# A change to a kernel

A Trainium2 kernel in Tile. Each change is traced through the code before it is run; then its result is given, and at the end why.

## The inputs

From the reference program:

~~~python
D_MODEL = 2048
BATCH = 1
SEQ = 256
DEPTH = 1
DEC_BATCH = 8
DEC_SEQ = 8
PAST_LEN = 1024
PAGE_SIZE = 128
D_CONV = D_MODEL // 2
CONV_WIDTH = 3
HEAD_DIM = 64
N_HEADS = (D_MODEL // 2) // HEAD_DIM
N_KV_HEADS = N_HEADS // 4
GROUP = N_HEADS // N_KV_HEADS
D_ATTN = N_HEADS * HEAD_DIM
D_KV = N_KV_HEADS * HEAD_DIM
WINDOW = 128
NUM_BUCKETS = 32
MAX_DISTANCE = 128
D_FF = -(-8 * D_MODEL // (3 * 256)) * 256
EPS = 1e-6
SPLIT_SIZES = (D_CONV, D_CONV, D_CONV, D_ATTN, D_KV, D_KV, D_MODEL, D_MODEL)
D_IN_PROJ = 3 * D_CONV + D_ATTN + 2 * D_KV + 2 * D_MODEL
kernel_name = 'hybrid_shortconv_swa_sink_decoder_step'
_drawn_inputs = setup_inputs
def setup_inputs(seed: int = 0) -> dict:
    key = jax.random.key(seed)
    ks = jax.random.split(key, 20)
    f32 = jnp.float32
    wc = min(WINDOW, PAST_LEN)
    def nrm(k, shape, scale):
        return jax.random.normal(k, shape, f32) * scale
    return {
        'x_prompt': nrm(ks[0], (BATCH, SEQ, D_MODEL), 1.0),
        'x_sample': nrm(ks[1], (DEC_BATCH, DEC_SEQ, D_MODEL), 1.0),
        'cache_k': nrm(ks[2], (DEPTH, DEC_BATCH, wc, N_KV_HEADS, HEAD_DIM), 1.0),
        'cache_v': nrm(ks[3], (DEPTH, DEC_BATCH, wc, N_KV_HEADS, HEAD_DIM), 1.0),
        'state_conv': nrm(ks[4], (DEPTH, DEC_BATCH, CONV_WIDTH - 1, D_CONV), 1.0),
        'rel_bias': nrm(ks[5], (NUM_BUCKETS, N_HEADS), 0.5),
        'w_in': nrm(ks[6], (DEPTH, D_MODEL, D_IN_PROJ), D_MODEL ** -0.5),
        'w_conv': nrm(ks[7], (DEPTH, CONV_WIDTH, D_CONV), CONV_WIDTH ** -0.5),
        'w_conv_out': nrm(ks[8], (DEPTH, D_CONV, D_MODEL), D_CONV ** -0.5),
        'sinks': nrm(ks[9], (DEPTH, N_HEADS), 0.5),
        'w_attn_out': nrm(ks[10], (DEPTH, D_ATTN, D_MODEL), D_ATTN ** -0.5),
        'w_o': nrm(ks[11], (DEPTH, D_MODEL, D_MODEL), D_MODEL ** -0.5),
        'g_mix': 1.0 + nrm(ks[12], (DEPTH, D_MODEL), 0.02),
        'g_ffn': 1.0 + nrm(ks[13], (DEPTH, D_MODEL), 0.02),
        'w_gate': nrm(ks[14], (DEPTH, D_MODEL, D_FF), D_MODEL ** -0.5),
        'w_up': nrm(ks[15], (DEPTH, D_MODEL, D_FF), D_MODEL ** -0.5),
        'w_down': nrm(ks[16], (DEPTH, D_FF, D_MODEL), D_FF ** -0.5),
        'g_final': 1.0 + nrm(ks[17], (D_MODEL,), 0.02),
    }
def setup_inputs(seed=0):
    import zlib
    import numpy as np
    out = dict(_drawn_inputs(seed))
    spreads = {}
    factors = {'sinks': 8.0, 'g_ffn': 4.149, 'g_final': 2.825}
    for name, (base, spread) in spreads.items():
        noise = np.random.default_rng([zlib.crc32(name.encode()), seed]).standard_normal(out[name].shape)
        drawn = base * np.exp(spread * noise) if base else spread * noise
        out[name] = __import__('jax').numpy.asarray(drawn.astype(out[name].dtype))
    for name, factor in factors.items():
        out[name] = (out[name] * factor).astype(out[name].dtype)
    return out
~~~

## The kernel

This version passes the check below. Parts that the changes do not touch are left out, as marked.

~~~python
import math
from contextlib import ExitStack
import concourse.bass as bass
import concourse.tile as tile
from concourse import mybir
from concourse._compat import with_exitstack
F32 = mybir.dt.float32
F32R = mybir.dt.float32r
AF = mybir.ActivationFunctionType
ALU = mybir.AluOpType
AX = mybir.AxisListType
PSUM = bass.MemoryType.PSUM
D = 2048
TP, NB, TS = 256, 8, 8
T = TP + NB * TS
DC = 1024
NH, NKV, HD, GRP = 16, 4, 64, 4
DKV = NKV * HD
WIN = 128
NBK = 32
B = 32
FF = 5632
EPS = 1e-6
NEG = -1.0e30
P = 128
KC = D // P
CW = 256
KT = 4
O_B, O_C, O_H, O_Q = 0, DC, 2 * DC, 3 * DC
O_GC = O_Q + NH * HD
O_GA = O_GC + D
EL = 384
VX = 16 + KC * T
LAG = 3
VW = 16
E0 = D - 512
TR = T - P
TM = T + TR
XB = [1] * 4 + [2] * 6
TOK = [(0, 128), (128, 128), (256, 64)]
@with_exitstack
def hybrid_layer(ctx: ExitStack, tc: tile.TileContext, a: dict, o: list):
# ... lines 43 to 47 left out
    cst = ctx.enter_context(tc.tile_pool(name="cst", bufs=1))
    wp = ctx.enter_context(tc.tile_pool(name="wp", bufs=3))
    wk = ctx.enter_context(tc.tile_pool(name="wk", bufs=2))
    acc = ctx.enter_context(tc.tile_pool(name="acc", bufs=4, space=PSUM))
    aux_p = ExitStack()
    aux = [aux_p.enter_context(tc.tile_pool(name="aux", bufs=4, space=PSUM))]
    dr = ctx.enter_context(tc.tile_pool(name="dr", bufs=1, space=bass.MemoryType.DRAM))
    def ps_acc(name):
        return acc.tile([P, 512], F32, tag="acc", name=name)
    def ps_aux(name):
        return aux[0].tile([P, 512], F32, tag="aux", name=name)
    uid = [0]
    def u(s):
        uid[0] += 1
        return f"{s}_{uid[0]}"
    def after(*marks):
        es = ExitStack()
        for m in marks:
            es.enter_context(tc.issue_after(m.ins))
        return es
    UL = TP + 2 + NB * (TS + 2)
    def tmp(tag, name):
        return wk.tile([P, UL], F32, tag=tag, name=u(name))
    def raw_tile():
        return wp.tile([P, KT, CW], F32, tag="wraw", name=u("wraw"), bufs=4)
    def halves_of(ap):
        return ap.rearrange("p (two i) -> p two i", two=2)
    def pairs_of(ap):
        return ap.rearrange("p (i two) -> p two i", two=2)
    def moving(ap):
        return ap.rearrange("p (two i) -> p i two", two=2)
    def moving_blocks(ap):
        return ap.rearrange("p (b two i) -> p b i two", two=2, i=64)
    def blocks_of(ap):
        return ap.rearrange("p (b two i) -> p b two i", two=2, i=64)
    def taken_blocks(ap):
        return ap.rearrange("p (b i two) -> p b two i", two=2, i=64)
    def stored(ap):
        return ap.rearrange("p (m two j) -> p m two j", two=2, j=4)
    def taken(ap):
        return ap.rearrange("p (m j two) -> p m two j", two=2, j=4)
    def moving_eights(ap):
        return ap.rearrange("p (m two j) -> p m j two", two=2, j=4)
    def row_tiles(pool, names, n, tags=None):
        tiles = [pool.tile([P, n * T], F32R, tag=t, name=n_) for n_, t in zip(names, tags or names)]
        return [lambda k, t=t: t[:, k * T:(k + 1) * T] for t in tiles]
    def part_tiles():
        hi = wp.tile([P, KT, CW], F32R, tag="whi", name=u("whi"), bufs=3)
        lo = wp.tile([P, KT, CW], F32R, tag="wlo", name=u("wlo"), bufs=3)
        return hi, lo
    def split_to(hi, lo, src):
        last["hi"] = nc.scalar.activation(hi, src, AF.Copy)
        last["lo"] = nc.vector.tensor_sub(lo, src, hi.bitcast(F32))
    def load_cols(w, k0, n, c0, behind=()):
        raw = raw_tile()
        mark["load"] = nc.sync.dma_start(raw[:, :n, :], w[c0 // CW, :, k0:k0 + n, :])
        hi, lo = part_tiles()
        with after(*behind):
            split_to(hi[:, :n, :], lo[:, :n, :], raw[:, :n, :])
        return hi, lo
    mark = {}
    side_work = [None]
    pending = []
    last = {}
    def tick():
        if side_work[0] is not None:
            with after(*last.values()):
                next(side_work[0], None)
    def passes(order, end):
        seq, low = [], []
        for k, c in order:
            if end and low and low[-1][1] != c:
                seq, low = seq + low, []
            seq += [(k, c, 0), (k, c, 1)]
            low.append((k, c, 2))
            if len(low) > LAG:
                seq.append(low.pop(0))
        return seq + low
    def product(load, nk, xh, xl, name, tiles=None, loaded=None, moving=moving):
        ps = [ps_acc(u(name)) for _ in range(2)]
        k0 = 0
# ... lines 129 to 138 left out
                last["mm"] = nc.tensor.matmul(
                    ps[c][:, :T], w[:, k, c * P:(c + 1) * P], moving(x(kc)),
                    start=(kc == 0 and i == 0), stop=(kc == nk - 1 and i == 2),
                )
# ... lines 143 to 148 left out
    def split_row(hi, lo, src):
        hi, lo, src = halves_of(hi), halves_of(lo), pairs_of(src)
        last["hi"] = nc.scalar.activation(hi, src, AF.Copy)
        last["lo"] = nc.vector.tensor_sub(lo, src, hi.bitcast(F32))
    def over_partitions(out, src, hi, lo):
        nc.scalar.activation(halves_of(hi), pairs_of(src), AF.Copy)
        nc.vector.tensor_sub(halves_of(lo), pairs_of(src), halves_of(hi).bitcast(F32))
        return lambda: [
            nc.tensor.matmul(out, ones_r, moving(part), start=i == 0, stop=i == 1) for i, part in enumerate((hi, lo))
        ]
    def flip(ap):
        *rest, (step, n) = ap.ap
        return bass.AP(ap.tensor, ap.offset + (n - 1) * step, [*rest, (-step, n)])
    ident = cst.tile([P, P], F32, name="ident")
    ones = cst.tile([P, 1], F32, name="ones")
    ones_r = cst.tile([P, P], F32R, name="ones_r")
    nc.vector.memset(ones, 1.0)
    nc.vector.tensor_copy(ones_r, ones.to_broadcast([P, P]))
    st_sb = cst.tile([P, 8, 2 * NB], F32, name="st_sb")
    sink_bc = cst.tile([P, NH], F32, name="sink_bc")
    nsink = cst.tile([P, NH], F32, name="nsink")
    sink_s = cst.tile([P, 1], F32, name="sink_s")
    bias_s = cst.tile([P, WIN + TS], F32, name="bias_s")
    blk = cst.tile([64, NB], F32, name="blk")
    rb = cst.tile([P, T], F32, name="rb")
    rbsq = cst.tile([P, T], F32, name="rbsq")
    rbq = cst.tile([P, T], F32, name="rbq")
    def rstd_of(ss, shape, name, pool, out=None):
        v = pool.tile(shape, F32, tag=f"rs_v{shape[1]}", name=u(name))
        nc.vector.tensor_scalar(v, ss, 1.0 / D, EPS, op0=ALU.mult, op1=ALU.add)
        return inv_root(v, shape, name, pool, out)
    def inv_root(v, shape, name, pool, out=None):
        s = pool.tile(shape, F32, tag=f"rs_s{shape[1]}", name=u(name))
        r = pool.tile(shape, F32, tag=f"rs_r{shape[1]}", name=u(name))
        last["root"] = nc.scalar.activation(s, v, AF.Sqrt)
        nc.vector.reciprocal(r, s)
        nc.vector.scalar_tensor_tensor(s, r, -0.5, r, op0=ALU.mult, op1=ALU.mult)
        nc.vector.tensor_mul(s, s, v)
        out = r if out is None else out
        last["inv"] = nc.vector.scalar_tensor_tensor(out, s, 1.5, r, op0=ALU.add, op1=ALU.mult)
        return out
    def sum_root(ss, shape, name, pool):
        v, s, r = (pool.tile(shape, F32, name=name + x) for x in "vsr")
        nc.scalar.activation(r, ss, AF.Abs_reciprocal_sqrt, bias=eps, scale=1.0 / D)
        nc.scalar.activation(v, ss, AF.Identity, bias=eps, scale=1.0 / D)
        nc.vector.tensor_mul(s, r, r)
        nc.vector.tensor_mul(s, s, v)
        nc.vector.tensor_scalar(v, s, 0.375, -1.25, op0=ALU.mult, op1=ALU.add)
        nc.vector.tensor_mul(v, v, s)
        nc.vector.scalar_tensor_tensor(r, v, 1.875, r, op0=ALU.add, op1=ALU.mult)
        return r
    xp = ctx.enter_context(tc.tile_pool(name="xp", bufs=1))
    xh, xl = row_tiles(xp, ("xh_t", "xl_t"), KC, ("xh", "xl"))
    xv = xp.tile([P, VX + 56], F32, name="xv")
    g_mix, g_ffn, wcv, g_fin = xv[:, 0:VW], xv[:, VX:VX + 16], xv[:, VX + 16:VX + 40], xv[:, VX + 40:]
    hT = xv[:, VW:VX].rearrange("p (k t) -> p k t", k=KC)
    e_scr = dr.tile([NH, EL], F32, name="e_scr")
    def turned_rows(name, flipped, blocks, run):
        scr = dr.tile([blocks * B, 4 * run], F32, name=name)
        rows = scr.rearrange("(b i) (a x) -> a i b x", i=B, x=run)
        for a_ in range(4):
            nc.gpsimd.dma_start(rows[a_], flipped[a_ * B:(a_ + 1) * B].rearrange("p (b x) -> p b x", x=run))
        return scr
    def in_pair(c0, name, **kw):
        return product(lambda k0, n: load_cols(w_in, k0, n, c0), KC, xh, xl, name, **kw)
    zp = ExitStack()
    zz = zp.enter_context(tc.tile_pool(name="zz", bufs=1, side="right"))
    qs = zz.tile([P, 2, NB, GRP * TS], F32, name="qs")
    kT = zz.tile([P, 2, T], F32, name="kT")
    vT = zz.tile([P, 2, T], F32, name="vT")
    vn = [zz.tile([P, DKV], F32, name=f"vn{t}") for t in range(3)]
    xacc = zz.tile([P, T], F32, name="xacc")
    relT = zz.tile([NH, NBK], F32, name="relT")
    sp = ExitStack()
    st = sp.enter_context(tc.tile_pool(name="st", bufs=1))
    def x_load(i, eng=nc.sync):
        c0, c1 = (VW + sum(XB[:j]) * T if 0 < j < len(XB) else j and VX + 56 for j in (i, i + 1))
        return eng.dma_start(xv[:, c0:c1], a["x_v"][:, c0:c1])
    x_load(0)
    first_w = wp.tile([P, KT // 2, 2 * DKV], F32, tag="wraw", name="first_w", bufs=4)
# ... lines 229 to 231 left out
    first_root = st.tile([P, 1], F32, name="first_root")
# ... lines 233 to 241 left out
    def x_prep(kc):
        hi, lo, x, g = halves_of(xh(kc)), halves_of(xl(kc)), pairs_of(hT[:, kc, :]), g_mix[:, kc:kc + 1]
        if kc == 0:
            m1 = nc.vector.tensor_scalar(hi, x, g, None, op0=ALU.mult)
        else:
            m1 = nc.scalar.activation(hi, x, AF.Copy, scale=g)
        m2 = nc.vector.scalar_tensor_tensor(lo, x, g, hi.bitcast(F32), op0=ALU.mult, op1=ALU.subtract)
        mark[kc] = (m1, m2)
    CK = 2 * DKV
    pairs = {0: first_w}
    def load_kv(k0, n):
        if k0 - k0 % 2 not in pairs:
            pairs[k0] = wp.tile([P, KT // 2, CK], F32, tag="wraw", name=u("wraw"), bufs=4)
        raw = pairs[k0 - k0 % 2][:, k0 % 2:]
        if k0 == 0:
            with after(behind):
                nc.scalar.activation(first_root, ones, AF.Sqrt)
        else:
            nc.sync.dma_start(raw[:, :n, :], w_kv[0, :, k0:k0 + n, :])
        hi = wp.tile([P, KT // 2, CK], F32R, tag="whi", name=u("whi"), bufs=3)
        lo = wp.tile([P, KT // 2, CK], F32R, tag="wlo", name=u("wlo"), bufs=3)
        with after(*mark[k0]):
            if k0 == 0:
                for c0, c1 in ((0, P), (P, CW), (CW, CK)):
                    last["hi"] = nc.scalar.activation(hi[:, 0, c0:c1], raw[:, 0, c0:c1], AF.Copy)
                last["lo"] = nc.vector.tensor_sub(lo[:, 0, :], raw[:, 0, :], hi[:, 0, :].bitcast(F32))
            elif k0 == 4:
                for k in range(n):
                    split_to(hi[:, k, :], lo[:, k, :], raw[:, k, :])
            else:
                split_to(hi[:, :n, :], lo[:, :n, :], raw[:, :n, :])
        return hi, lo
    def kv_product(tiles, x_after):
        ps = [ps_acc(u("kv")) for _ in range(4)]
        k0 = 0
        x_prep(0)
        for i, n in enumerate(tiles):
            hi, lo = load_kv(k0, n)
            if i == 0:
                x_prep(1)
            for b in x_after.get(i, ()):
                x_load(b)
            order = [(k, c) for k in range(n) for c in range(4)]
            if k0 + n == KC:
                order.sort(key=lambda kc: kc[1])
            seq = passes(order, k0 + n == KC)
            if i == 0:
                seq.sort(key=lambda kcm: kcm[2])
            for k, c, m in seq:
                kc = k0 + k
                if k0 and (k, c, m) == (0, 3 if n > 1 else 1, 0) and k0 + n < KC:
                    for kk in range(tiles[i + 1]):
                        x_prep(k0 + n + kk)
                    tick()
                w, x = ((hi, xh), (hi, xl), (lo, xh))[m]
                last["mm"] = nc.tensor.matmul(
                    ps[c][:, :T], w[:, k, c * P:(c + 1) * P], moving(x(kc)),
                    start=(kc == 0 and m == 0), stop=(kc == KC - 1 and m == 2),
                )
            k0 += n
            if i == 0:
                tick()
        return ps
    sk = a["sinks"]
    gate = st.tile([P, 1], F32, name="gate")
    def small_loads():
        behind = nc.gpsimd.tensor_copy(gate, xh(7)[:, 0:1].bitcast(F32))
        with after(behind):
            nc.gpsimd.dma_start(relT, a["rel_bias"].rearrange("b h -> h b"))
            nc.gpsimd.dma_start(sink_bc, sk[0].partition_broadcast(P))
            nc.gpsimd.dma_start(sink_s, bass.AP(sk.tensor, sk.offset, [[1, NH], [0, TS], [1, 1]]))
            nc.gpsimd.dma_start(st_sb, a["state_t"])
            nc.gpsimd.dma_start(blk, a["c_block"])
    def squares(*chunks):
        for k in chunks:
            t = tmp("t" + "abcd"[k % 4], "sq")[:, :T] if k else xacc
            nc.scalar.activation(t, hT[:, k, :], AF.Square)
            if k:
                nc.vector.tensor_add(xacc, xacc, t)
    def start_rest():
        yield
        squares(0)
        yield
        squares(1)
        yield
        squares(2)
        yield
        squares(3)
        for k in range(4, 12, 2):
            yield
            if k == 6:
                small_loads()
            squares(k, k + 1)
    side_work[0] = start_rest()
    ps_kv = kv_product([1] * 4 + [2] * 6, {i: (i + 1,) for i in range(1, 9)})
    for _ in side_work[0]:
        pass
    for c in range(2):
        nc.scalar.activation(kT[:, c, :], ps_kv[c][:, :T], AF.Copy)
    for c in range(2):
        nc.scalar.activation(vT[:, c, :], ps_kv[2 + c][:, :T], AF.Copy)
    sp.close()
    class spare:
        @staticmethod
        def tile(shape, dtype, tag, name):
            return tmp({"v": "tb", "s": "tc", "r": "td"}[tag[3]], name)[:, :shape[1]]
    def first_norm():
        squares(12, 13, 14, 15)
        nc.vector.tensor_scalar(nsink, sink_bc, -1.0, None, op0=ALU.mult)
        e_sb = pr.tile([P, 2, 2 * WIN], F32, tag="w", name="e_sb", bufs=1).rearrange("p g k -> p (g k)")[:NH, :EL]
        nc.vector.memset(e_sb, NEG)
        prb = ps_aux("prb")
        sums = over_partitions(prb[:, :T], xacc, at_h(7), at_h(6))
        at, one_each = [_bucket(c) for c in range(WIN)], NBK // 2
        nc.gpsimd.tensor_copy(e_sb[:, WIN - 1:WIN - 1 + one_each], relT[:, :one_each])
        for b in range(one_each, NBK):
            c, n = WIN - 1 + at.index(b), at.count(b)
            nc.gpsimd.tensor_copy(e_sb[:, c:c + n], relT[:, b:b + 1].to_broadcast([NH, n]))
        yield
        sums()
        rstd_of(prb[:, :T], [P, T], "r1", spare, out=rb)
        nc.vector.tensor_scalar(rbq, rb, HD ** -0.5, None, op0=ALU.mult)
        for z in (vT, kT):
            for c in range(2):
                nc.vector.tensor_mul(z[:, c, :], z[:, c, :], rb)
        nc.vector.tensor_mul(rbsq, rb, rb)
        nc.gpsimd.dma_start(e_scr, e_sb)
        nc.gpsimd.dma_start(
            bias_s, bass.AP(e_scr.tensor, e_scr.offset + WIN - TS, [[EL, NH], [1, TS], [1, WIN + TS]])
        )
        yield
        yield
        yield
    yp = ExitStack()
    yy = yp.enter_context(tc.tile_pool(name="yy", bufs=1))
    cv_h, cv_l = row_tiles(yy, ("cv_h", "cv_l"), 8)
    at_row = 2 * T
    at_t = yy.tile([P, 8 * at_row], F32R, name="at_t")
    def at_h(ch):
        return at_t[:, ch * at_row:ch * at_row + T]
    def at_l(ch):
        return at_t[:, ch * at_row + T:(ch + 1) * at_row]
    g18 = yy.tile([P, 8, 2 + 2 * NB], F32, name="g18")
    pr_p = ExitStack()
    pr = pr_p.enter_context(tc.tile_pool(name="pr", bufs=1, side="right"))
    k2 = pr.tile([P, NKV, 2, TP], F32R, name="k2")
    k2h, k2l = k2[:, :, 0], k2[:, :, 1]
    def q2(ch, par):
        o = ch * at_row + par * TP
        return at_t[:, o:o + TP]
    def kv_turn(t):
        t0, tn = TOK[t]
        nb, zs = tn // B, (vT, kT)[:1 + (t > 0)]
        run = len(zs) * 2 * B
        flipped = pr.tile([P, 512], F32, tag="T", name=u("kvT"), bufs=3)[:, :nb * run]
        blocks = flipped.rearrange("p (b z c j) -> p z c b j", b=nb, c=2, j=B)
        for i, z in enumerate(zs):
            nc.vector.transpose(blocks[:, i], z[:, :, t0:t0 + tn].rearrange("p c (b i) -> p c b i", i=B))
        rows = pr.tile([P, 512], F32, tag="rows", name=u("rows"), bufs=3)[:tn, :4 * run]
        nc.gpsimd.dma_start(rows, turned_rows(f"kv_scr{t}", flipped, nb, run))
        return rows.rearrange("p (a z c j) -> p z a c j", a=4, c=2, j=B)
    def kv_natural(t, rows):
        t0, tn = TOK[t]
        def natural(out, z):
            nc.scalar.activation(out[:tn, :].rearrange("p (c a j) -> p a c j", c=2, j=B), rows[:, z], AF.Copy)
        natural(vn[t], 0)
        if t > 0:
            kn = pr.tile([P, 4, WIN], F32, tag="s", name=u("kn"), bufs=3).rearrange("p g k -> p (g k)")[:, :DKV]
# ... lines 410 to 418 left out
    def cache_shift():
        for b in range(0, NB, 2):
            for dst, src in ((nk_s, a["cache_k"]), (nv_s, a["cache_v"])):
                with after(mark["load"]):
                    nc.sync.dma_start(
                        dst[0, b:b + 2, 0:WIN - TS].rearrange("b t h d -> t b (h d)"),
                        src[0, b:b + 2, TS:WIN].rearrange("b t h d -> t b (h d)"),
                    )
                yield
    def bias_load(kv, gp):
        bias = pr.tile([P, 2, 2 * WIN], F32, tag="bias", name=u("bias"), bufs=2)
        nc.gpsimd.dma_start(
            bias,
            bass.AP(
                e_scr.tensor, e_scr.offset + (kv * GRP + gp * 2) * EL, [[1, P], [EL, 2], [1, 2 * WIN]]
            ),
        )
        return bias
    def prompt_scores(kv, gp, bias):
        j, par = kv // 2, kv % 2
        s = pr.tile([P, 4, WIN], F32, tag="s", name=u("s"), bufs=3)
# ... lines 440 to 451 left out
        w = pr.tile([P, 2, 2 * WIN], F32, tag="w", name=u("w"), bufs=1)
# ... lines 453 to 458 left out
    def prompt_softmax(kv, gp, s):
        h0 = kv * GRP + gp * 2
        mx = wk.tile([P, 2, 2], F32, tag="mx", name=u("mx"))
        den = wk.tile([P, 2, 2], F32, tag="den", name=u("den"))
        es = wk.tile([P, 2, 2], F32, tag="es", name=u("es"))
# ... lines 464 to 476 left out
    def prompt_norm(s, den, es):
        nc.vector.tensor_add(den, den, es)
        nc.vector.reciprocal(den, den)
        for n in range(4):
            nc.vector.tensor_scalar(s[:, n], s[:, n], den[:, n // 2, n % 2:n % 2 + 1], None, op0=ALU.mult)
    def prompt_turn(s):
        flipped = pr.tile([P, 4, 4, B], F32, tag="T", name=u("T"), bufs=3)
        nc.vector.transpose(flipped.rearrange("p b n j -> p n b j"), s.rearrange("p n (b i) -> p n b i", i=B))
        return turned_rows(u("p_scr"), flipped.rearrange("p b n j -> p (b n j)"), 4, 4 * B)
    def by_head(x):
        return x.rearrange("p a g j -> p g a j")
    def prompt_masked(sides, pt, side):
        late = by_head(pt[:, :, 2:4])
        for out, m in ((side, 0), (late, 1)):
            mask = sides[:, m].rearrange("p (a j) -> p a j", j=B).unsqueeze(1).to_broadcast([P, 2, 4, B])
            nc.vector.tensor_mul(out, late, mask)
    def prompt_pv(pts, side, vm):
        po = [ps_aux(u("po")) for _ in range(4)]
        def add(bank, kv, cols, w, x, start, stop):
            vals = slice(kv * HD, (kv + 1) * HD)
            out = po[bank][kv % 2 * 64:kv % 2 * 64 + 64, cols]
            nc.tensor.matmul(
                out.rearrange("p (g a j) -> p g a j", g=2, j=B), w[:, vals], x, start=start, stop=stop
            )
# ... lines 501 to 516 left out
    def to_rows(ch, n, t0, tn, src):
        rows = at_t.rearrange("p (c w) -> p c w", w=at_row)[:, ch:ch + n]
        dh, dl = (
            rows[:, :, o:o + tn].rearrange("p c (m two j) -> p c m two j", two=2, j=4) for o in (t0, T + t0)
        )
        two_to(dh, dl, src.rearrange("p (c m j two) -> p c m two j", c=n, two=2, j=4))
    def two_to(dh, dl, src):
        nc.scalar.activation(dh, src, AF.Copy)
        nc.vector.tensor_sub(dl, src, dh.bitcast(F32))
    units = [(j * 2 + par, gp) for j in range(2) for gp in range(2) for par in range(2)]
    def prompt_weights(scrs):
        bias, sc, sm = {}, {}, {}
        bias[0] = bias_load(*units[0])
# ... lines 530 to 540 left out
    def prompt_values(pv, scrs):
        sides = pv.tile([P, 2, WIN], F32, name="sides")
# ... lines 543 to 552 left out
        pts = [pv.tile([P, 2, 4, 4, B], F32, name=f"pT{kv}") for kv in range(NKV)]
        side = [pv.tile([P, 2, 2, 4, B], F32, name=f"side{kv}") for kv in range(NKV)]
        vm = [pv.tile([P, DKV], F32, name=f"vm{t}") for t in range(3)] + [vn[1]]
# ... lines 556 to 570 left out
    def sample_attention(sm):
        kf = sm.tile([P, NB, 2, W2], F32, tag="kf", name="kf")
        for h in range(0, NB, 2):
            nc.gpsimd.dma_start(kf[:, h:h + 2, :, 0:WIN], a["cache_kt"][:, h:h + 2])
        s = sm.tile([P, NB, W2], F32, name="s_s")
# ... lines 576 to 580 left out
        qo = sm.tile([P, 2, NB // 2, GRP * TS], F32, name="qo")
        for out, src in ((slice(0, 64), slice(64, P)), (slice(64, P), slice(0, 64))):
# ... lines 583 to 604 left out
        def vals(b):
            cv = sm.tile([P, DKV], F32, tag="ckv", name=u("cv"), bufs=8)
            nc.gpsimd.dma_start(cv, a["cache_v"][0, b].rearrange("t h d -> t (h d)"))
            return cv
        cvs = {b: vals(b) for b in range(NB)}
        mx = wk.tile([P, NB], F32, tag="smx", name="smx")
        den = wk.tile([P, NB], F32, tag="sden", name="sden")
        es = wk.tile([P, NB], F32, tag="ses", name="ses")
# ... lines 613 to 626 left out
        flipped = sm.tile([P, NB * W2], F32, tag="kf", name="sT")
# ... lines 628 to 632 left out
        ptw = sm.tile([P, NKV, NB, B], F32, tag="ptw", name="ptw")
# ... lines 634 to 636 left out
        pns = sm.tile([64, P], F32, name="pns")
# ... lines 638 to 642 left out
        ptn = sm.tile([64, NB, P], F32, tag="ptn", name="ptn")
# ... lines 644 to 649 left out
        so, half = [ps_aux(u("spo")) for _ in range(2)], NB // 2
        def add(b, kv, w, v, start, stop):
            nc.tensor.matmul(
                so[b // half][kv * B:(kv + 1) * B, b % half * HD:(b % half + 1) * HD], w, v[:, kv * HD:(kv + 1) * HD],
                start=start, stop=stop,
            )
# ... lines 656 to 664 left out
        flipped = sm.tile([P, NB, 2, B], F32, tag="kf", name="oT")
# ... lines 666 to 669 left out
        parts = [sm.tile([P, NB, 2, B], F32R, tag=t, name=n) for t, n in (("ptw", "oh"), ("ptn", "ol"))]
# ... lines 671 to 687 left out
    def keys_twice():
        for kv in range(NKV):
            j, r0 = kv // 2, kv % 2 * 64
            src = taken_blocks(kT[r0:r0 + 64, j, 0:TP])
            for o0 in (r0, 64 - r0):
                nc.scalar.activation(blocks_of(k2h[o0:o0 + 64, kv, :]), src, AF.Copy)
            for o0 in (r0, 64 - r0):
                nc.vector.tensor_sub(
                    blocks_of(k2l[o0:o0 + 64, kv, :]), src, blocks_of(k2h[r0:r0 + 64, kv, :]).bitcast(F32)
                )
            yield
    def kv_work():
        yield from first_norm()
        rows = []
        for t in range(3):
            rows.append(kv_turn(t))
            yield
        yield from keys_twice()
        for t in range(3):
            kv_natural(t, rows[t])
            yield
    def attention():
        scrs = []
        yield from prompt_weights(scrs)
        pr_p.close()
        with tc.tile_pool(name="pv", bufs=1, side="right") as pv:
            yield from prompt_values(pv, scrs)
        with tc.tile_pool(name="sm", bufs=1, side="right") as sm:
            yield from sample_attention(sm)
# ... lines 717 to 786 left out
    mm = mp_.enter_context(tc.tile_pool(name="mm", bufs=1, side="right"))
    m_h, m_l = row_tiles(mm, ("m_h", "m_l"), KC)
    def conv_state():
        nc.gpsimd.dma_start(ncv, g18)
        yield
        yield from cache_shift()
    side_work[0] = conv_state()
    for mp in range(8):
        c0 = mp * CW
# ... lines 796 to 818 left out
    hp = ctx.enter_context(tc.tile_pool(name="hp", bufs=1))
    hacc = hp.tile([P, T], F32, name="hacc")
    rb2 = hp.tile([P, T], F32, name="rb2")
    hh, hl = row_tiles(xp, ("hh_t", "hl_t"), KC, ("xh", "xl"))
    for mp in range(8):
        c0 = mp * CW
# ... lines 825 to 842 left out
    aux[0] = ctx.enter_context(tc.tile_pool(name="aux2", bufs=3, space=PSUM))
    row_p = ctx.enter_context(tc.tile_pool(name="row_p", bufs=1, space=PSUM))
    rowacc = row_p.tile([P, 512], F32, name="rowacc")
    fp = ctx.enter_context(tc.tile_pool(name="fp", bufs=1))
    op = ctx.enter_context(tc.tile_pool(name="op", bufs=1))
    FH = (28, 16)
    A_ALL = (2 * FH[0] + 1) * T
    ylow = op.tile([P, E0], F32, name="ylow")
    def a_two():
        flat = fp.tile([P, A_ALL], F32R, tag="at", name=u("a_t"))
        row = lambda k: flat[:, k * T:(k + 1) * T]
        return row, lambda k: row(FH[0] + k), row(2 * FH[0])
    def a_three():
        nf = FH[1]
        flat = fp.tile([P, A_ALL], F32R, tag="at", name=u("a_t"))
        low, first = nf * TM, nf * (TM + P)
        return (
            lambda k: flat[:, k * TM:(k + 1) * TM], lambda k: flat[:, low + k * P:low + (k + 1) * P],
            lambda k: flat[:, first + k * P:first + (k + 1) * P], flat[:, nf * (TM + 2 * P):],
        )
    def h_parts(k):
        return hT[:, k, 0:P], hT[:, k, P:]
    def down_weights(half, c0, k0):
        raw = wp.tile([P, 2, 512], F32, tag="wraw", name=u("wraw"), bufs=4)
        k = half * FH[0] + k0
        nc.sync.dma_start(raw, w_d[c0 // 512, :, k:k + 2, :])
        hi = wp.tile([P, 2, 512], F32R, tag="whi", name=u("whi"), bufs=3)
        lo = wp.tile([P, 2, 512], F32R, tag="wlo", name=u("wlo"), bufs=3)
        split_to(hi, lo, raw)
        return {k0 + j: (hi[:, j, :], lo[:, j, :]) for j in range(2)}
    def sets_of(nf):
        sets = [(k, k + 1) for k in range(0, nf, 2)]
        sets[-2:] = [sets[-2] + sets[-1]]
        return sets
    def down_first(c0):
        nf = FH[0]
        ps = [ps_acc(u("dn")) for _ in range(4)]
        sets = sets_of(nf)
        for i, ks in enumerate(sets):
            parts = {}
            for k in ks[::2]:
                parts |= down_weights(0, c0, k)
            end = i == len(sets) - 1
            order = [(k, c) for k in ks for c in range(4)]
            if end or i == 0:
                order.sort(key=lambda kc: kc[1])
            for k, c, m in passes(order, end):
                w, x = ((0, a_hi), (0, a_lo), (1, a_hi))[m]
                last["mm"] = nc.tensor.matmul(
                    ps[c][:, :T], parts[k][w][:, c * P:(c + 1) * P], moving(x(k)),
                    start=k == 0 and m == 0, stop=k == nf - 1 and m == 2,
                )
        for c in range(4):
            k = c0 // P + c
            nc.vector.tensor_add(hT[:, k, :], ps[c][:, :T], hT[:, k, :])
    def down(c0):
        nf = FH[1]
        ps = [ps_acc(u("dn")) for _ in range(4)]
        low = ps_aux(u("dl"))
        sets = sets_of(nf)
        for i, ks in enumerate(sets):
            parts = {}
            for k in ks[::2]:
                parts |= down_weights(1, c0, k)
            end = i == len(sets) - 1
            order = [(k, c) for k in ks for c in range(4)]
            if end or i == 0:
                order.sort(key=lambda kc: kc[1])
            for k, c, m in passes(order, end):
                cs = slice(c * P, (c + 1) * P)
                if m == 0:
                    nc.tensor.matmul(
                        ps[c], parts[k][0][:, cs], moving_eights(a_move(k)), start=k == 0, stop=False
                    )
                elif m == 1 and c == 0:
                    nc.tensor.matmul(
                        low, a_low(k), moving(parts[k][0]), start=k == 0, stop=k == nf - 1
                    )
                elif m == 2:
                    last["mm"] = nc.tensor.matmul(
                        ps[c][:, :T], parts[k][1][:, cs], moving_eights(a_move(k)[:, :T]),
                        start=False, stop=k == nf - 1,
                    )
            if pending and i % 2 == 1:
                with after(last["lo"], last["mm"]):
                    pending.pop(0)()
        mark["out"] = []
        for c in range(4):
            k = c0 // P + c
            first, rest = h_parts(k)
            nc.vector.tensor_add(first, first, ps[c][:, 0:P])
            nc.vector.tensor_add(rest, rest, ps[c][:, P:T])
            mark["out"].append(nc.vector.tensor_add(rest, rest, ps[c][:, T:]))
        rows = ylow[:, c0:c0 + 512].rearrange("p (a two k j) -> p two k a j", a=4, two=2, k=2)
        for par in range(2):
            nc.scalar.activation(
                rows[:, par], low.rearrange("p (k a j two) -> p two k a j", k=2, a=4, two=2)[:, par], AF.Copy
            )
    for half in range(2):
        f0 = 0 if half == 0 else FH[0]
        nf = FH[half]
        if half == 0:
            a_hi, a_lo, a_spare = a_two()
        else:
            a_move, a_low, a_first, free = a_three()
        for fpair in range(nf // 2):
            c0 = (f0 + fpair * 2) * P
            psg = product(
                lambda k0, n: load_cols(w_g, k0, n, c0), KC,
                hh, hl, "fg",
            )
            if half == 0 and fpair == 0:
                pss = ps_aux("pss2")
                over_partitions(pss[:, :T], hacc, a_hi(FH[0] - 1), a_spare)()
                rstd_of(pss[:, :T], [P, T], "r2", hp, out=rb2)
            gs = []
            for c in range(2):
                t, t2 = tmp("ta", "gs")[:, :T], tmp("tb", "sg")[:, :T]
                nc.vector.tensor_mul(t, psg[c][:, :T], rb2)
                last["sig"] = nc.scalar.activation(t2, t, AF.Sigmoid)
                nc.vector.tensor_mul(t, t, t2)
                nc.vector.tensor_mul(t, t, rb2)
                gs.append(t)
            psu = product(
                lambda k0, n: load_cols(w_u, k0, n, c0), KC,
                hh, hl, "fu",
            )
# ... lines 970 to 979 left out
                last["lo"] = nc.vector.tensor_sub(a_low(f), first, a_first(f).bitcast(F32))
        if half == 1:
            ya = xp.tile([P, 2, D], F32, tag="xh", name="ya")
            y0, gfb = ya[:, 0, :], ya[:, 1, :]
            nc.gpsimd.dma_start(gfb, a["g_final"].partition_broadcast(P))
            ssf = op.tile([P, 5], F32, name="ssf")
            yacc = op.tile([P, TR], F32, name="yacc")
            def row_squares(i, src):
                jk = op.tile([P, 512], F32, tag="jk", name=u("jk"))
                nc.scalar.activation(
                    jk[:, :src.shape[-1]], src, AF.Square, scale=D ** -0.5, accum_out=ssf[:, i:i + 1]
                )
            def rows_turn(c0):
                flipped = op.tile([P, 512], F32, tag="jk", name=u("yT")).rearrange("p (b k j) -> p b k j", b=4, k=4)
                nc.vector.transpose(
                    flipped.rearrange("p b k j -> p k b j"),
                    hT[:, c0 // P:c0 // P + 4, 0:P].rearrange("p k (b i) -> p k b i", i=B),
                )
                rows = turned_rows(f"y_scr{c0}", flipped.rearrange("p b k j -> p (b k j)"), 4, 4 * B)
                nc.gpsimd.dma_start(y0[:, c0:c0 + 512], rows)
            def rows_of(c0):
                y = y0[:, c0:c0 + 512]
                nc.vector.tensor_add(y, y, ylow[:, c0:c0 + 512])
                row_squares(c0 // 512, y)
                nc.vector.tensor_mul(y, y, gfb[:, c0:c0 + 512])
            def rest_square(k):
                sq = tmp("td", "sq")[:, :TR] if k else yacc
                nc.scalar.activation(sq, hT[:, k, P:T], AF.Square)
                return sq
            def rest_factor(k):
                rest = hT[:, k, P:T]
                last["hi"] = nc.scalar.activation(rest, rest, AF.Copy, scale=g_fin[:, k:k + 1])
            def rest_of(chunks):
                for k in chunks:
                    sq = rest_square(k)
                    if k:
                        nc.vector.tensor_add(yacc, yacc, sq)
                    rest_factor(k)
            warm = op.tile([P, 1], F32, name="warm")
            eps = op.tile([P, 1], F32, name="eps")
            nc.vector.memset(eps, EPS)
            with after(last["sig"]):
                nc.scalar.activation(warm, ones, AF.Abs_reciprocal_sqrt)
        for c0 in range(0, D if half == 0 else E0, 512):
            if half == 0:
                down_first(c0)
            else:
                down(c0)
                if c0 + 512 < E0:
                    pending.append(lambda c0=c0: rows_turn(c0))
                else:
                    rows_turn(c0)
                pending.append(lambda c0=c0: rest_of(range(c0 // P, c0 // P + 4)))
                pending.append(lambda c0=c0: rows_of(c0))
    nf = FH[1]
    es = slice(E0, D)
    held = []
    more = xp.tile([P, 5 * KT * CW], F32R, tag="xl", name="more")
    blocks = [t[:, i * KT * CW:(i + 1) * KT * CW].rearrange("p (k n) -> p k n", k=2) for t in (free, more) for i in range(5)]
    for j in range(nf // 2):
        raw = wp.tile([P, 2, 512], F32, tag="wraw", name=u("wraw"), bufs=4)
        nc.sync.dma_start(raw, w_d[E0 // 512, :, FH[0] + 2 * j:FH[0] + 2 * j + 2, :])
        if j < 5:
            hi, lo = blocks[2 * j:2 * j + 2]
        else:
            hi = wp.tile([P, 2, 512], F32R, tag="whi", name=u("whi"), bufs=3)
            lo = wp.tile([P, 2, 512], F32R, tag="wlo", name=u("wlo"), bufs=3)
# ... lines 1047 to 1052 left out
    for i, ks in enumerate(sets):
# ... lines 1054 to 1057 left out
        for k, c, m in passes(order, end) if end else [(k, c, m) for m in (0, 2) for k, c in order]:
            cs = slice(c * P, (c + 1) * P)
            if m == 0:
# ... lines 1061 to 1063 left out
                )
            elif m == 2:
                last["mm"] = nc.tensor.matmul(
                    ps[c][:, :T], held[k][1][:, cs], moving_eights(a_move(k)[:, :T]),
                    start=False, stop=k == nf - 1, skip_group_check=True,
                )
        if pending and i % 2 == 0:
            with after(last["lo"], last["mm"]):
                pending.pop(0)()
    s3, h3, v, r = (op.tile([P, 1], F32, name=n) for n in ("s3", "h3", "vf", "rr"))
    nc.vector.tensor_reduce(s3, ssf[:, 0:3], axis=AX.X, op=ALU.add)
    nc.vector.tensor_scalar(s3, s3, EPS, None, op0=ALU.add)
    nc.vector.tensor_scalar(h3, s3, -0.5, None, op0=ALU.mult)
    sqs = []
    for c in range(4):
        k = E0 // P + c
        first, rest = h_parts(k)
        with after(*(last[n] for n in ("lo", "out") if n in last)):
            nc.vector.tensor_add(rest, rest, ps[c][:, P:T])
            last["out"] = nc.vector.tensor_add(rest, rest, ps[c][:, T:])
        sqs.append(rest_square(k))
        with after(last["out"]):
# ... lines 1086 to 1101 left out
            last["mm"] = nc.tensor.matmul(
                halves[h][:, :256], x, moving_blocks(wh[:, h * 256:(h + 1) * 256]), start=k == m == 0,
                stop=k == nf - 1 and m == 1,
            )
# ... lines 1106 to 1110 left out
                    last["mm"] = nc.tensor.matmul(
                        halves[c // 2][:, c % 2 * P:(c % 2 + 1) * P], hT[:, E0 // P + c, 0:P], moving(ident), start=False,
                        stop=False, is_transpose=True,
                    )
# ... lines 1115 to 1117 left out
    for k0, k1 in ((0, 3), (3, 5), (5, 8), (8, 10), (10, 13), (13, 15), (15, KC)):
# ... lines 1119 to 1129 left out
    nc.scalar.activation(r, part, AF.Abs_reciprocal_sqrt, bias=s3)
# ... lines 1131 to 1147 left out
_INS = ['x_v', 'cache_k', 'cache_kt', 'cache_v', 'state_t', 'rel_bias', 'w_in', 'w_kv',
        'w_conv_out', 'sinks', 'w_attn_out', 'w_o', 'w_gate', 'w_up', 'w_down', 'g_final']
_OUTS = [(P, D), (P, KC, T - P), (1, 1, WIN, NKV, HD), (1, 1, WIN, NKV, HD),
         (1, NB, WIN, NKV, HD), (1, NB, WIN, NKV, HD), (P, 8, 2 + 2 * NB)]
def _bucket(dist):
    half = NBK // 2
    if dist < half:
        return dist
    return min(half + int(math.log(dist / half) / math.log(WIN / half) * (NBK - half)), NBK - 1)
def kernel(**inputs):
# ... lines 1158 to 1165 left out
    def by_feature(rows):
        return _np.asarray(rows).T.reshape(-1, P, rows.shape[0]).transpose(1, 0, 2)
# ... lines 1168 to 1176 left out
    def by_block(w, n=CW):
        return w.reshape(-1, P, w.shape[1] // n, n).transpose(2, 1, 0, 3)
# ... lines 1179 to 1189 left out
    for name, v in [(n, inputs[n]) for n in _INS] + [("c_block", block)]:
        v = _np.ascontiguousarray(v)
        arrays[f"in_{name}_dram"] = v
        args[name] = nc.dram_tensor(f"in_{name}_dram", v.shape, _mybir.dt.from_np(v.dtype), kind="ExternalInput").ap()
    for i, shape in enumerate(_OUTS):
        outs.append(nc.dram_tensor(f"out_{i}_dram", shape, F32, kind="ExternalOutput").ap())
# ... lines 1196 to 1208 left out
~~~

## The check

Each version is built for the chip and then run in the instruction-level simulator with its race detector on. The run must end, and the outputs must be finite and agree with the reference within bounds. A version can fail by a data race, a semaphore race, a deadlock, NaN or inf, wrong values, a read of memory that it has not written, or a refusal by the build. The simulator fills memory that was never written with NaN and refuses most reads of bytes that still belong to an earlier tile. Tile gives a tile its slot at its first write; tiles of one tag take their slots in the order in which the code first writes them, while other ready work may be reordered; a deadlock over slots is found when the kernel is built.

## Change 1, to the kernel above

~~~diff
--- before.py
+++ after.py
@@ -36,7 +36,7 @@
 E0 = D - 512
 TR = T - P
 TM = T + TR
-XB = [1] * 4 + [2] * 6
+XB = [1] * 6 + [2] * 5
 TOK = [(0, 128), (128, 128), (256, 64)]
 @with_exitstack
 def hybrid_layer(ctx: ExitStack, tc: tile.TileContext, a: dict, o: list):
@@ -163,6 +163,8 @@
     ones = cst.tile([P, 1], F32, name="ones")
     ones_r = cst.tile([P, P], F32R, name="ones_r")
     nc.vector.memset(ones, 1.0)
+    eps = cst.tile([P, 1], F32, name="eps")
+    nc.gpsimd.memset(eps, EPS)
     nc.vector.tensor_copy(ones_r, ones.to_broadcast([P, P]))
     st_sb = cst.tile([P, 8, 2 * NB], F32, name="st_sb")
     sink_bc = cst.tile([P, NH], F32, name="sink_bc")
@@ -173,30 +175,17 @@
     rb = cst.tile([P, T], F32, name="rb")
     rbsq = cst.tile([P, T], F32, name="rbsq")
     rbq = cst.tile([P, T], F32, name="rbq")
-    def rstd_of(ss, shape, name, pool, out=None):
-        v = pool.tile(shape, F32, tag=f"rs_v{shape[1]}", name=u(name))
-        nc.vector.tensor_scalar(v, ss, 1.0 / D, EPS, op0=ALU.mult, op1=ALU.add)
-        return inv_root(v, shape, name, pool, out)
-    def inv_root(v, shape, name, pool, out=None):
-        s = pool.tile(shape, F32, tag=f"rs_s{shape[1]}", name=u(name))
-        r = pool.tile(shape, F32, tag=f"rs_r{shape[1]}", name=u(name))
-        last["root"] = nc.scalar.activation(s, v, AF.Sqrt)
-        nc.vector.reciprocal(r, s)
-        nc.vector.scalar_tensor_tensor(s, r, -0.5, r, op0=ALU.mult, op1=ALU.mult)
-        nc.vector.tensor_mul(s, s, v)
-        out = r if out is None else out
-        last["inv"] = nc.vector.scalar_tensor_tensor(out, s, 1.5, r, op0=ALU.add, op1=ALU.mult)
-        return out
-    def sum_root(ss, shape, name, pool):
+    def sum_root(ss, shape, name, pool, out=None):
         v, s, r = (pool.tile(shape, F32, name=name + x) for x in "vsr")
-        nc.scalar.activation(r, ss, AF.Abs_reciprocal_sqrt, bias=eps, scale=1.0 / D)
+        last["root"] = nc.scalar.activation(r, ss, AF.Abs_reciprocal_sqrt, bias=eps, scale=1.0 / D)
         nc.scalar.activation(v, ss, AF.Identity, bias=eps, scale=1.0 / D)
         nc.vector.tensor_mul(s, r, r)
         nc.vector.tensor_mul(s, s, v)
         nc.vector.tensor_scalar(v, s, 0.375, -1.25, op0=ALU.mult, op1=ALU.add)
         nc.vector.tensor_mul(v, v, s)
-        nc.vector.scalar_tensor_tensor(r, v, 1.875, r, op0=ALU.add, op1=ALU.mult)
-        return r
+        out = r if out is None else out
+        last["inv"] = nc.vector.scalar_tensor_tensor(out, v, 1.875, r, op0=ALU.add, op1=ALU.mult)
+        return out
     xp = ctx.enter_context(tc.tile_pool(name="xp", bufs=1))
     xh, xl = row_tiles(xp, ("xh_t", "xl_t"), KC, ("xh", "xl"))
     xv = xp.tile([P, VX + 56], F32, name="xv")
@@ -218,6 +207,7 @@
     vT = zz.tile([P, 2, T], F32, name="vT")
     vn = [zz.tile([P, DKV], F32, name=f"vn{t}") for t in range(3)]
     xacc = zz.tile([P, T], F32, name="xacc")
+    sq_total, sq_more = (zz.tile([P, 2 * T], F32, name=n) for n in ("sq_total", "sq_more"))
     relT = zz.tile([NH, NBK], F32, name="relT")
     sp = ExitStack()
     st = sp.enter_context(tc.tile_pool(name="st", bufs=1))
@@ -255,7 +245,7 @@
         raw = pairs[k0 - k0 % 2][:, k0 % 2:]
         if k0 == 0:
             with after(behind):
-                nc.scalar.activation(first_root, ones, AF.Sqrt)
+                nc.scalar.activation(first_root, ones, AF.Abs_reciprocal_sqrt)
         else:
             nc.sync.dma_start(raw[:, :n, :], w_kv[0, :, k0:k0 + n, :])
         hi = wp.tile([P, KT // 2, CK], F32R, tag="whi", name=u("whi"), bufs=3)
@@ -265,9 +255,6 @@
                 for c0, c1 in ((0, P), (P, CW), (CW, CK)):
                     last["hi"] = nc.scalar.activation(hi[:, 0, c0:c1], raw[:, 0, c0:c1], AF.Copy)
                 last["lo"] = nc.vector.tensor_sub(lo[:, 0, :], raw[:, 0, :], hi[:, 0, :].bitcast(F32))
-            elif k0 == 4:
-                for k in range(n):
-                    split_to(hi[:, k, :], lo[:, k, :], raw[:, k, :])
             else:
                 split_to(hi[:, :n, :], lo[:, :n, :], raw[:, :n, :])
         return hi, lo
@@ -312,28 +299,21 @@
             nc.gpsimd.dma_start(sink_s, bass.AP(sk.tensor, sk.offset, [[1, NH], [0, TS], [1, 1]]))
             nc.gpsimd.dma_start(st_sb, a["state_t"])
             nc.gpsimd.dma_start(blk, a["c_block"])
-    def squares(*chunks):
-        for k in chunks:
-            t = tmp("t" + "abcd"[k % 4], "sq")[:, :T] if k else xacc
-            nc.scalar.activation(t, hT[:, k, :], AF.Square)
-            if k:
-                nc.vector.tensor_add(xacc, xacc, t)
+    def squares(g):
+        src = hT[:, 2 * g:2 * g + 2, :].rearrange("p k t -> p (k t)")
+        nc.scalar.activation(sq_more if g else sq_total, src, AF.Square)
     def start_rest():
-        yield
-        squares(0)
-        yield
-        squares(1)
-        yield
-        squares(2)
-        yield
-        squares(3)
-        for k in range(4, 12, 2):
+        for i in range(len(XB) - 2):
             yield
-            if k == 6:
+            if i == 4:
                 small_loads()
-            squares(k, k + 1)
+            if i >= 5:
+                g = i - 5
+                squares(g)
+                if g:
+                    nc.gpsimd.tensor_tensor(sq_total, sq_total, sq_more, op=ALU.add)
     side_work[0] = start_rest()
-    ps_kv = kv_product([1] * 4 + [2] * 6, {i: (i + 1,) for i in range(1, 9)})
+    ps_kv = kv_product(XB, {i: (i + 1,) for i in range(1, len(XB) - 1)})
     for _ in side_work[0]:
         pass
     for c in range(2):
@@ -343,34 +323,39 @@
     sp.close()
     class spare:
         @staticmethod
-        def tile(shape, dtype, tag, name):
-            return tmp({"v": "tb", "s": "tc", "r": "td"}[tag[3]], name)[:, :shape[1]]
+        def tile(shape, dtype, name):
+            return tmp({"v": "tb", "s": "tc", "r": "td"}[name[-1]], name)[:, :shape[1]]
     def first_norm():
-        squares(12, 13, 14, 15)
         nc.vector.tensor_scalar(nsink, sink_bc, -1.0, None, op0=ALU.mult)
         e_sb = pr.tile([P, 2, 2 * WIN], F32, tag="w", name="e_sb", bufs=1).rearrange("p g k -> p (g k)")[:NH, :EL]
-        nc.vector.memset(e_sb, NEG)
-        prb = ps_aux("prb")
-        sums = over_partitions(prb[:, :T], xacc, at_h(7), at_h(6))
+        nc.gpsimd.memset(e_sb, NEG)
         at, one_each = [_bucket(c) for c in range(WIN)], NBK // 2
         nc.gpsimd.tensor_copy(e_sb[:, WIN - 1:WIN - 1 + one_each], relT[:, :one_each])
         for b in range(one_each, NBK):
             c, n = WIN - 1 + at.index(b), at.count(b)
             nc.gpsimd.tensor_copy(e_sb[:, c:c + n], relT[:, b:b + 1].to_broadcast([NH, n]))
+        for g in range(4, 8):
+            squares(g)
+            nc.vector.tensor_add(sq_total, sq_total, sq_more)
+            if g == 5:
+                yield
+        nc.vector.tensor_add(xacc, sq_total[:, :T], sq_total[:, T:])
+        prb = ps_aux("prb")
+        sums = over_partitions(prb[:, :T], xacc, at_h(7), at_h(6))
         yield
         sums()
-        rstd_of(prb[:, :T], [P, T], "r1", spare, out=rb)
+        sum_root(prb[:, :T], [P, T], "r1", spare, out=rb)
         nc.vector.tensor_scalar(rbq, rb, HD ** -0.5, None, op0=ALU.mult)
-        for z in (vT, kT):
-            for c in range(2):
-                nc.vector.tensor_mul(z[:, c, :], z[:, c, :], rb)
-        nc.vector.tensor_mul(rbsq, rb, rb)
+        nc.scalar.activation(rbsq, rb, AF.Square)
         nc.gpsimd.dma_start(e_scr, e_sb)
         nc.gpsimd.dma_start(
             bias_s, bass.AP(e_scr.tensor, e_scr.offset + WIN - TS, [[EL, NH], [1, TS], [1, WIN + TS]])
         )
         yield
-        yield
+        for c in range(2):
+            nc.gpsimd.tensor_tensor(kT[:, c, :], kT[:, c, :], rb, op=ALU.mult)
+        for c in range(2):
+            nc.vector.tensor_mul(vT[:, c, :], vT[:, c, :], rb)
         yield
     yp = ExitStack()
     yy = yp.enter_context(tc.tile_pool(name="yy", bufs=1))
@@ -923,9 +908,7 @@
                         ps[c][:, :T], parts[k][1][:, cs], moving_eights(a_move(k)[:, :T]),
                         start=False, stop=k == nf - 1,
                     )
-            if pending and i % 2 == 1:
-                with after(last["lo"], last["mm"]):
-                    pending.pop(0)()
+            row_work(c0, i)
         mark["out"] = []
         for c in range(4):
             k = c0 // P + c
@@ -954,7 +937,7 @@
             if half == 0 and fpair == 0:
                 pss = ps_aux("pss2")
                 over_partitions(pss[:, :T], hacc, a_hi(FH[0] - 1), a_spare)()
-                rstd_of(pss[:, :T], [P, T], "r2", hp, out=rb2)
+                sum_root(pss[:, :T], [P, T], "r2", hp, out=rb2)
             gs = []
             for c in range(2):
                 t, t2 = tmp("ta", "gs")[:, :T], tmp("tb", "sg")[:, :T]
@@ -1009,15 +992,23 @@
             def rest_factor(k):
                 rest = hT[:, k, P:T]
                 last["hi"] = nc.scalar.activation(rest, rest, AF.Copy, scale=g_fin[:, k:k + 1])
-            def rest_of(chunks):
-                for k in chunks:
+            def rest_four(c0):
+                for k in range(c0 // P, c0 // P + 4):
                     sq = rest_square(k)
                     if k:
                         nc.vector.tensor_add(yacc, yacc, sq)
                     rest_factor(k)
+            turns = {
+                (512, 1): (rows_turn, 0), (512, 3): (rest_four, 0),
+                (1024, 1): (rows_of, 0), (1024, 2): (rows_turn, 512), (1024, 4): (rest_four, 512),
+                (E0, 0): (rows_of, 512), (E0, 1): (rest_four, 1024), (E0, 3): (rows_of, 1024),
+            }
+            def row_work(c0, i):
+                work = turns.pop((c0, i), None)
+                if work:
+                    with after(last["lo"], last["mm"]):
+                        work[0](work[1])
             warm = op.tile([P, 1], F32, name="warm")
-            eps = op.tile([P, 1], F32, name="eps")
-            nc.vector.memset(eps, EPS)
             with after(last["sig"]):
                 nc.scalar.activation(warm, ones, AF.Abs_reciprocal_sqrt)
         for c0 in range(0, D if half == 0 else E0, 512):
@@ -1025,12 +1016,8 @@
                 down_first(c0)
             else:
                 down(c0)
-                if c0 + 512 < E0:
-                    pending.append(lambda c0=c0: rows_turn(c0))
-                else:
+                if c0 + 512 == E0:
                     rows_turn(c0)
-                pending.append(lambda c0=c0: rest_of(range(c0 // P, c0 // P + 4)))
-                pending.append(lambda c0=c0: rows_of(c0))
     nf = FH[1]
     es = slice(E0, D)
     held = []
@@ -1067,9 +1054,8 @@
                     ps[c][:, :T], held[k][1][:, cs], moving_eights(a_move(k)[:, :T]),
                     start=False, stop=k == nf - 1, skip_group_check=True,
                 )
-        if pending and i % 2 == 0:
-            with after(last["lo"], last["mm"]):
-                pending.pop(0)()
+        row_work(E0, i)
+    assert not turns
     s3, h3, v, r = (op.tile([P, 1], F32, name=n) for n in ("s3", "h3", "vf", "rr"))
     nc.vector.tensor_reduce(s3, ssf[:, 0:3], axis=AX.X, op=ALU.add)
     nc.vector.tensor_scalar(s3, s3, EPS, None, op0=ALU.add)
~~~

### Trace

1. The hunks, in diff order.
   - `XB` becomes six ones and five twos.
   - `eps` moves from `op` to `cst`, with its memset on gpsimd.
   - `rstd_of` and `inv_root` go, and `sum_root` gains `out`.
   - `zz` gains `sq_total` and `sq_more`, [P, 640] F32 each.
   - `first_root` changes its function, and the `k0 == 4` branch goes.
   - `squares`, `start_rest` and the `kv_product` call are redone over chunk pairs.
   - `spare.tile` takes its tag from the last letter of the name.
   - `first_norm` is reordered: memset on Pool, kT product on Pool, yields moved.
   - `pending` gives way to `turns` and `row_work`; `rest_of` becomes `rest_four`.
   - `assert not turns` is added.

2. `XB` sums to 6 + 10 = 16 chunks over 11 blocks. For i ≥ 1, `x_load(i)` runs from `VW + sum(XB[:i]) * T`; for i = 10 the end is `VX + 56`, so the vectors at the end are still loaded. The map loads block i+1 at trips 1 to 9, blocks 2 to 10. Block 0 is printed; block 1's load is among left-out lines, as it was needed before. Does every `x_prep` follow its load? At trip i the load of block i+1 is issued before the pass loop that calls `x_prep` for tile i+1. It does.

3. `load_kv` by hand. k0=4 creates `pairs[4]` and writes half 0. k0=5 takes `pairs[4][:, 1:]` and writes half 1. k0=6, 8, ..., 14 have n=2 and take whole pairs. `mark[5]` is set at trip 4, where n=1 triggers on `(0, 1, 0)`, and `mark[6]` at trip 5, whose `tiles[6]` is 2, giving `x_prep(6)` and `x_prep(7)`. Every mark exists when read. The extra `whi`/`wlo` tile is written in code order and freed by its matmuls.

4. Ticks. One falls at trip 0 and one at each of trips 1 to 9, ten in all. `start_rest` has 9 yields, so tick n runs body i = n-2, and tick 10 runs i=8. `small_loads` is i=4, tick 6, trip 5. It reads `xh(7)`: is that written? In that trip `x_prep(7)` stands before `tick()`. The read follows the write. Bodies 5 to 8 run squares g = 0 to 3, chunks 0 to 7, whose blocks have long been loaded.

5. Square sums. g=0 writes `sq_total`, so no unwritten read occurs; g=1, 2, 3 write `sq_more` on ScalarE and Pool adds. The next `squares` overwrites `sq_more` while Pool may still read it; Tile tracks that WAR dependency between engines. `first_norm` adds g = 4 to 7 on VectorE. Then `xacc` is the sum of both halves, the even and odd chunks, 16 in total. `xacc` has its only write here, before `over_partitions` reads it. The Pool operands are F32 in SBUF, which the Trainium skill's GPSIMD page allows; none is in PSUM.

6. `sum_root`. With y = r²·v the factor is 0.375y² - 1.25y + 1.875, which is 1 at y=1 with zero first and second derivative, so the coarse root is refined. `v` is overwritten only after `s` holds r²v, and `out=rb` differs from `r`. `spare` gets "r1v", "r1s" and "r1r", hence tags tb, tc and td, three separate slots. With `hp`, three separately named tiles of 1280 B replace three tagged ones of the same size. ScalarE reads `prb` from PSUM, which that engine may do. `eps` is written at the start, in `cst`, before any use. The printed calls of `rstd_of` are both replaced, and `last["root"]` and `last["inv"]` keep their names.

7. Does moving `rb` behind a second yield expose an early reader? The old order wrote `rb`, `rbq` and `rbsq` after yield 1; the new writes them after yield 2, with four yields in both. kT and vT are scaled after yield 3, before yield 4 and so before `kv_turn`. The readers of `rbq` and `rbsq` in `q_out` and the convolution part, and the ticks in `product`, are left out. A product has 16 chunks, and a tick per weight tile of 4 would reach the third tick within the first product, but that rate is not printed. This stays a residual risk, not a finding.

8. `e_sb`: Pool memset, then Pool copies on partitions 0 to 15, all core 0's own, with Tile's waits as well. `relT` comes from `small_loads`, issued earlier. The DMA to `e_scr` still follows.

9. Space in the `pr` phase, in bytes.
   - `wp`: 16384 + 12288 + 12288 = 40960.
   - `wk`: 4 tags × 2 × 1376 + 384 = 11392.
   - `cst`: 6144 + 32 = 6176.
   - `xp`: 40960 + 20768 = 61728.
   - `zz`: 11648 + 5120 = 16768.
   - `yy`: 41536.
   - `pr`: 8192 + 3 × 6144 + 4096 + 2048 = 32768.
   - Sum: 211328, against about 208 KiB, the usable size the Trainium skill's SBUF page gives.

   About 1,500 bytes remain. Tiles in left-out lines could use them; the printed ones fit. `pv` totals 28672, below `pr`. `sm`, with `W2` taken as 136 from `bias_s`, is about 31000, also below.

10. `turns`. `sets_of(16)` gives 7 sets, i = 0 to 6. In `down(512)` keys 1 and 3 go; in `down(1024)` keys 1, 2 and 4. `row_work(E0, i)` needs i = 0, 1 and 3; the last loop's `sets` is left out, but 8 weight pairs grouped by `sets_of` give 7. Then the assertion holds. `row_work` is bound before the first `down` call, inside `if half == 1`.

11. Data through `turns`. `rows_turn(0)` runs after `down(0)` updated hT; `rows_of(0)` at (1024, 1) follows it. `rows_turn(512)` precedes `rows_of(512)`, and `rows_turn(1024)`, called directly, precedes `rows_of(1024)`. `rest_four(0)` writes `yacc` first at k=0. All three `ssf` columns are written by (E0, 3), before `tensor_reduce(s3, ssf[:, 0:3])`.

    Could the one `jk` slot lock? The order is yT 0, jk 0, yT 512, yT 1024, jk 512, jk 1024. Each tile is freed by work traced before the next one's first write, and every `after` edge points to an earlier instruction. No cycle forms.

12. Weighing. No certain fault appears in the printed lines. The riskiest new access is Pool's add of `sq_more` between ScalarE writes, closed by Tile's dependency tracking of that tile. What remains open is the margin of about 1,500 bytes and the unseen tick rate before the first `rb` reader. The forecast is a pass.

Verdict before the run: it passes the check (chance of passing: 80 in 100).

### Result

The version passed the check.

## Why change 1 passed

A near version read memory that it had not written, or went out of bounds:

~~~text
RuntimeError: Attempt to read data for sbuf tensor xh_t_91 (id: 19) accessed memory that's uninitialized
~~~

From that version to this one:

~~~diff
--- before.py
+++ after.py
@@ -306,5 +306,5 @@
         for i in range(len(XB) - 2):
             yield
-            if i == 3:
+            if i == 4:
                 small_loads()
             if i >= 5:
~~~

The place most easily broken is the gate of `small_loads`, which reads `xh(7)[:, 0:1]` and so needs `x_prep(7)` traced first. With six single blocks, one tick falls after trip 0 and one inside each of trips 1 to 9. The generator yields before each body, so tick n runs body i = n - 2.

With `if i == 4:` the gate comes in tick 6, at trip 5. There k0 = 5 and `tiles[i + 1]` is 2, so `x_prep(k0 + n + kk)` prepares chunks 6 and 7, and `tick()` stands after that loop. The order is exact, with no trip to spare.

With `if i == 3:` the gate comes in tick 5, at trip 4, where only chunk 5 has just been prepared; chunk 7's part of the `xh_t` tile has no writer yet. In this kernel Tile orders a read only behind a write traced before it. The message names `xh_t_91` as read while uninitialized. It names no instruction, but the two versions differ only in when `small_loads` is traced, and its one read of that tile is the gate's `tensor_copy`. The tick count comes from the code, and the refusal of unwritten memory from the check's stated rule and the message.

In the kernel before the change the gate stood at `k == 6`, tick 7, trip 6. With four single blocks, chunks 6 and 7 were prepared at trip 4, so it had room.

On a chip. No chip run of this version is shown, and a pass in the simulator leaves that open.

The trace in hindsight. The forecast was right. Step 4 decided it: body i=4 at tick 6, trip 5, with `x_prep(7)` before `tick()`. Step 12 nevertheless ranked the `sq_more` add as the riskiest access.

Step 6 is false in "with zero first and second derivative". At y = 1 the factor 0.375y² - 1.25y + 1.875 has first derivative -0.5 and second 0.75. It is the factor times √y whose first two derivatives vanish, so the refinement still holds.

Step 7's tick rate and step 10's last `sets` rested on left-out lines or a guess; step 2 left block 1's load unseen. The pass settles, for the build and simulator only, that the space fits, that no early `rb` read failed the check and that `turns` empties.

To carry over. When a change regroups the blocks of a loop that also advances a side generator, recount which trip each generator body lands in, and check that every chunk the body reads is written earlier in the traced order.
